# A change to a kernel

A Trainium2 kernel in Tile. Each change is traced through the code before it is run; then its result is given, and at the end why.

## The inputs

From the reference program:

~~~python
D_MODEL = 1024
BATCH = 1
SEQ = 4096
DEPTH = 2
DEC_BATCH = 1
DEC_SEQ = 64
PAST_LEN = 256
CHUNK = 64
N_A = DEPTH // 2
N_B = DEPTH - N_A
D_CONV = D_MODEL
CONV_WIDTH = 31
N_HEADS = 16
N_KV_HEADS = 2
GROUP = N_HEADS // N_KV_HEADS
HEAD_DIM = 64
ATTN_DIM = N_HEADS * HEAD_DIM
KV_DIM = N_KV_HEADS * HEAD_DIM
WINDOW = 128
WINDOW_CHUNKS = WINDOW // CHUNK
EPS = 1e-6
NEG_INF = -1e30
kernel_name = 'streaming_conformer_swa_sink_yoco'
_drawn_inputs = setup_inputs
def setup_inputs(seed: int = 0) -> dict:
    key = jax.random.key(seed)
    ks = jax.random.split(key, 24)
    f32 = jnp.float32
    def nrm(k, shape, scale):
        return jax.random.normal(k, shape, f32) * scale
    rows = min(WINDOW, PAST_LEN)
    return {
        'x_prompt': nrm(ks[0], (BATCH, SEQ, D_MODEL), 1.0),
        'x_sample': nrm(ks[1], (DEC_BATCH, DEC_SEQ, D_MODEL), 1.0),
        'state_conv': nrm(ks[2], (N_A, DEC_BATCH, CONV_WIDTH - 1, D_CONV), 0.5),
        'cache_k': nrm(ks[3], (DEC_BATCH, rows, N_KV_HEADS, HEAD_DIM), 1.0),
        'cache_v': nrm(ks[4], (DEC_BATCH, rows, N_KV_HEADS, HEAD_DIM), 1.0),
        'a_pre_g': 1.0 + nrm(ks[5], (N_A, D_MODEL), 0.05),
        'a_w_in': nrm(ks[6], (N_A, D_MODEL, 3 * D_CONV), D_MODEL ** -0.5),
        'a_b_in': nrm(ks[7], (N_A, 3 * D_CONV), 0.02),
        'a_w_dw': nrm(ks[8], (N_A, CONV_WIDTH, D_CONV), CONV_WIDTH ** -0.5),
        'a_b_dw': nrm(ks[9], (N_A, D_CONV), 0.02),
        'a_ln_g': 1.0 + nrm(ks[10], (N_A, D_CONV), 0.05),
        'a_ln_b': nrm(ks[11], (N_A, D_CONV), 0.02),
        'a_w_out': nrm(ks[12], (N_A, D_CONV, D_MODEL), D_CONV ** -0.5),
        'a_b_out': nrm(ks[13], (N_A, D_MODEL), 0.02),
        'a_post_g': 1.0 + nrm(ks[14], (N_A, D_MODEL), 0.05),
        'kv_g': 1.0 + nrm(ks[15], (D_MODEL,), 0.05),
        'w_kv': nrm(ks[16], (D_MODEL, 2 * KV_DIM), D_MODEL ** -0.5),
        'b_pre_g': 1.0 + nrm(ks[17], (N_B, D_MODEL), 0.05),
        'b_w_in': nrm(ks[18], (N_B, D_MODEL, 2 * ATTN_DIM), D_MODEL ** -0.5),
        'b_sinks': nrm(ks[19], (N_B, N_HEADS), 0.5),
        'b_w_out': nrm(ks[20], (N_B, ATTN_DIM, D_MODEL), ATTN_DIM ** -0.5),
        'b_post_g': 1.0 + nrm(ks[21], (N_B, D_MODEL), 0.05),
    }
def setup_inputs(seed=0):
    import zlib
    import numpy as np
    out = dict(_drawn_inputs(seed))
    spreads = {}
    factors = {'a_ln_b': 2.735, 'b_sinks': 3.232}
    for name, (base, spread) in spreads.items():
        noise = np.random.default_rng([zlib.crc32(name.encode()), seed]).standard_normal(out[name].shape)
        drawn = base * np.exp(spread * noise) if base else spread * noise
        out[name] = __import__('jax').numpy.asarray(drawn.astype(out[name].dtype))
    for name, factor in factors.items():
        out[name] = (out[name] * factor).astype(out[name].dtype)
    return out
~~~

## The kernel

This version passes the check below. Parts that the changes do not touch are left out, as marked.

~~~python
from collections import deque
from contextlib import ExitStack
import numpy as np
import concourse.bass as bass
import concourse.tile as tile
from concourse import mybir
from concourse.masks import make_identity
from concourse._compat import with_exitstack
F16 = mybir.dt.float16
F32 = mybir.dt.float32
AF = mybir.ActivationFunctionType
ALU = mybir.AluOpType
PSUM = bass.MemoryType.PSUM
DRAM = bass.MemoryType.DRAM
P = 128
D = 1024
KB = D // P
G4 = P // 4
GF = D // 4
W31 = 31
HALO = W31 - 1
CH = 64
NH = 16
HD = 64
WIN = 128
EPS = 1e-6
SX = 16.0
SW = 64.0
SP = SX * SW
SQ = 4.0
SN = 512.0
TA = 512
TB = 256
KH = KB // 2
HN = 512
NSLOT = 13
POOL_TAPS = 11
SPLIT_FIRST = ("ps_gl_0_0", "ps_a_0_0", "ps_gl_1_0", "ps_a_1_0")
# ... lines 39 to 44 stand in the diff
LA_TAIL = ((), (-3,), (), (-2,), (), (-1,), (), ())
OA_TAIL = (1, 1, 1, 1, 1, 1, 1, 1)
LA_ORDER = (
    ("load", 6), ("loadg", 2), ("var", 3), ("sum1", 5), ("gate", 1), ("low", 1), ("center", 4), ("yadd", -1),
    ("silu", 2), ("sum2", 4), ("half0", 0), ("bcast", 3), ("yout", -1), ("mean", 5), ("half1", 0),
)
EARLY_D = 5.0
TAIL_D = 0.5
TAIL_P = 5.2
EARLY_P = 10.0
PER = 9.7
SHARE = (0.2, 0.1, 0.2, 0.1, 0.2, 0.2)
G_AT = 2
R_DW, R_DWB, R_LG, R_LB, R_BIN, R_HIST = 0, 31, 32, 33, 34, 37
NROW = R_HIST + HALO
@with_exitstack
def tile_streaming_conformer(
    ctx: ExitStack,
    tc: tile.TileContext,
    ins: dict,
    outs: list,
):
    nc = tc.nc
    x_p = ins["x_prompt"][0]
    x_s = ins["x_sample"][0]
    y_p, y_s, cv_p, cv_s, ck_p, cvv_p, ck_s, cvv_s = outs
    y_p, y_s = y_p[0], y_s[0]
    SEQ = x_p.shape[0]
    NS = x_s.shape[0]
    NT = SEQ + NS
    cpool = ctx.enter_context(tc.tile_pool(name="const", bufs=1))
    wpool = ctx.enter_context(tc.tile_pool(name="weights", bufs=1))
    dpool = ctx.enter_context(tc.tile_pool(name="scratch", bufs=1, space=DRAM))
    pst = ctx.enter_context(tc.tile_pool(name="ps", bufs=2, space=PSUM))
    def ps_mm(shape, name):
        return pst.tile(shape, F32, tag="mm", name=name, bufs=3)
    pcv, pacc = {}, {}
    def ps_cv(shape, name):
        return pcv["pool"].tile(shape, F32, tag="cv", name=name)
    def ps_s2(shape, name):
        return pst.tile(shape, F32, tag="s2", name=name, bufs=1)
    def blocks(sizes):
        out = []
        t = 0
        for n in sizes:
            out.append((t, n, x_p, y_p, t, False))
            t += n
        assert t == SEQ
        return out, (SEQ, NS, x_s, y_s, 0, True)
    ident = cpool.tile([P, P], F32, name="ident")
    make_identity(nc, ident)
    neghalf = cpool.tile([P, 1], F32, name="neghalf")
    nc.gpsimd.memset(neghalf, -0.5)
    gsc = cpool.tile([P, 3, KB], F32, name="gsc")
    fold = cpool.tile([P, P], F32, name="fold")
    c_scr = dpool.tile([KB, P, NT], F32, name="c_scr")
    g_scr = dpool.tile([KB, P, NT], F32, name="g_scr")
    u_scr = dpool.tile([KB, P, HALO + CH], F32, name="u_scr")
    x1_scr = dpool.tile([NT, D], F32, name="x1_scr")
    def slot(shape, dt, name):
        return wpool.tile(shape, dt, tag="w", name=name, bufs=NSLOT)
    class Weight:
        def __init__(self, name):
            self.t = [[slot([P, 2, KH, HN], F16, f"{name}_{k}{n}") for n in range(2)] for k in range(2)]
        def at(self, z, kb, c0, cn):
            return self.t[kb // KH][c0 // HN][:, z, kb % KH, c0 % HN : c0 % HN + cn]
    class Narrow:
        def __init__(self, name):
            self.t = slot([P, 2, KB, 2 * P], F16, name)
        def at(self, z, kb, c0, cn):
            return self.t[:, z, kb, c0 : c0 + cn]
    w_a = Weight("w_a")
    w_gl = Weight("w_gl")
    w_gt = Weight("w_gt")
    def split_weight(dst, src, st, kbs, c0, cn, dc0, gain, pool_hi=False, now=True, quads=False):
        if quads:
            src_v = src.rearrange("(g kb c) n -> g c kb n", g=4, c=G4)
            for g in range(4):
                nc.sync.dma_start(
                    out=st[g * G4 : g * G4 + G4], in_=src_v[g, :, kbs[0] : kbs[0] + len(kbs), c0 : c0 + cn]
# ... lines 125 to 128 left out
        def split():
            for i, kb in enumerate(kbs):
# ... lines 131 to 135 left out
                else:
                    nc.scalar.activation(hi, st[:, i, :], AF.Copy, scale=sc)
# ... lines 138 to 173 left out
    def transpose_x(xh, n, hi, lo, half, name):
        ps = pst.tile([P, 4, P], F32, tag="tr", name=f"pst_{name}_{half}")
# ... lines 176 to 181 left out
    wk = ctx.enter_context(tc.tile_pool(name="wk", bufs=1))
# ... lines 183 to 187 left out
    wdw = pt[:, :, R_DW : R_DW + W31]
    def big(shape, dt, name):
        return wk.tile(shape, dt, tag="big", name=name, bufs=6)
    def quad(shape, dt, name):
        return wk.tile(shape, dt, tag="quad", name=name, bufs=8)
    ltiles = [(i * P, P, x_p, i * P) for i in range(SEQ // P)]
    ltiles.append((SEQ, NS, x_s, 0))
# ... lines 195 to 200 left out
    L = [dict(t=t) for t in ltiles]
    def ln_load(ti):
        t0, n, _, _ = L[ti]["t"]
        L[ti]["c"] = c = quad([P, KB, P], F32, f"c_{ti}")
        nc.sync.dma_start(out=c[:, :, :n], in_=c_scr[:, :, t0 : t0 + n].rearrange("k p t -> p k t"))
    def ln_loadg(ti):
        t0, n, _, _ = L[ti]["t"]
        L[ti]["g"] = g = (big if ti < 2 else quad)([P, KB, P], F32, f"g_{ti}")
        nc.sync.dma_start(out=g[:, :, :n], in_=g_scr[:, :, t0 : t0 + n].rearrange("k p t -> p k t"))
# ... lines 210 to 212 left out
    def ln_mean(ti):
        n = L[ti]["t"][1]
        L[ti]["mu"] = mu = pst.tile([P, 512], F32, tag="tr", name=f"mu_{ti}")
# ... lines 216 to 245 left out
    def ln_silu(ti):
# ... lines 247 to 252 left out
        for kb in range(KB):
            nc.scalar.activation(
                c[:, kb, :n], c[:, kb, :n], AF.Silu,
                scale=pt[:, kb, R_LG : R_LG + 1], bias=pt[:, kb, R_LB : R_LB + 1],
            )
    def ln_gate(ti):
# ... lines 259 to 262 left out
        nc.scalar.activation(hl[:, 0, :, :n], cc, AF.Copy, scale=SX)
# ... lines 264 to 294 left out
    def out_half(h):
        def run(ti):
            t0, n, xsrc, s0 = L[ti]["t"]
# ... lines 298 to 315 left out
    def y_add(ti):
# ... lines 317 to 319 left out
        for h in range(2):
            hs = slice(h * 512, h * 512 + 512)
            nc.vector.tensor_tensor(out=dst[h], in0=L[ti]["ps"][h], in1=rowv["bo"][:n, hs], op=ALU.add)
            nc.scalar.activation(
                L[ti]["hl"][:n, 0, 4 * h : 4 * h + 4], dst[h].rearrange("p (k t) -> p k t", k=4),
                AF.Square, scale=1.0 / SP, accum_out=ssq[:n, h : h + 1],
# ... lines 326 to 331 left out
    def y_out(ti):
        t0, n, _, _ = L[ti]["t"]
# ... lines 334 to 340 left out
        nc.sync.dma_start(out=x1_scr[t0 : t0 + n, :], in_=x[:n])
    def y_add_sb(ti):
# ... lines 343 to 346 left out
            nc.vector.tensor_tensor(out=y[:n, hs], in0=L[ti]["ps"][h], in1=rowv["bo"][:n, hs], op=ALU.add)
        junk = L[ti]["hl"][:n, 0]
        ssq = tn.tile([P, 1], F32, tag="ssqy", name=f"sy_{ti}", bufs=4)
        nc.scalar.activation(
            junk, y[:n].rearrange("p (k t) -> p k t", k=KB), AF.Square, scale=1.0 / SP, accum_out=ssq[:n]
        )
        L[ti]["r"] = rstd_of(tn, ssq[:n], n, 1.0 / D, EPS, f"ry_{ti}")
    def y_out_sb(ti):
        t0, n, _, _ = L[ti]["t"]
# ... lines 356 to 360 left out
        nc.sync.dma_start(out=x1_scr[t0 : t0 + n, :], in_=x[:n])
# ... lines 362 to 366 left out
    with ExitStack() as ph:
        pa = ph.enter_context(tc.tile_pool(name="pa", bufs=2, reuse_waits="tile"))
# ... lines 369 to 371 left out
        halo_s = pt[:, :, R_HIST : R_HIST + HALO]
        sizes = [TA] * (SEQ // TA)
        bl, sb = blocks(sizes)
        bl.append(sb)
        SB = len(bl) - 1
        def in_jobs(b):
            t0, T, xsrc, _, s0, samp = bl[b]
            hT = []
            def alloc():
# ... lines 381 to 383 left out
                else:
                    hT.extend((big if b % 3 == 1 else quad)([P, 4, TA], F16, f"hT_{b}_{q}") for q in range(4))
            def mk(i):
# ... lines 387 to 389 left out
                def load():
                    if b == 1:
                        tag = ("pacc", "pacc", "cout", "prod")[i]
                        box["x"] = pa.tile([P, TC], F32, tag=tag, name=f"x_{b}_{i}", bufs=1 + (i < 2))
# ... lines 394 to 396 left out
                def norm():
                    ssq = tn.tile([P, 1], F32, tag="ssqx", name=f"ssq_{b}_{i}", bufs=4)
                    junk = pa.tile([P, D], F16, tag="sig", name=f"junk_{b}_{i}")
                    nc.scalar.activation(junk[:n], box["x"][:n], AF.Square, scale=1.0 / SX, accum_out=ssq[:n])
                    box["r"] = rstd_of(tn, ssq[:n], n, 1.0 / D, EPS / (SX * SX), f"r_{b}_{i}")
                def scale():
# ... lines 403 to 405 left out
                    else:
                        nc.scalar.activation(x, x, AF.Copy, scale=box["r"][:n, 0:1])
                def tr(half):
                    def run():
                        if not hT:
                            alloc()
                        transpose_x(box["x"], n, hT[half][:, :, tk], hT[2 + half][:, :, tk], half, f"a{b}_{i}")
                    return run
                return load, norm, (scale, tr(0), tr(1))
            loads, norms, trs = zip(*(mk(i) for i in range((T + P - 1) // P)))
            return hT, loads, norms, trs
        hT, loads, norms, trs = in_jobs(0)
        apg = big([1, D], F32, "apg")
        nc.sync.dma_start(out=apg, in_=ins["a_pre_g"])
        loads[0]()
        ps = pst.tile([P, 4, P], F32, tag="tr", name="pst_apg")
        for kb in range(KB):
            nc.tensor.transpose(ps[:, 0, kb : kb + 1], apg[:, kb * P : (kb + 1) * P], ident[:1, :1])
        nc.vector.tensor_scalar_mul(gsc[:, 0, :], ps[:, 0, :KB], SW)
        nc.vector.memset(halo_p, 0.0)
        def load_params():
            rows = quad([NROW, D], F32, "rows")
            def row(r, n, src):
                nc.sync.dma_start(out=rows[r : r + n, :], in_=src)
            row(R_BIN, 3, ins["a_b_in"][0].rearrange("(r n) -> r n", r=3))
            row(R_DW, W31, ins["a_w_dw"][0])
            row(R_DWB, 1, ins["a_b_dw"])
            row(R_LG, 1, ins["a_ln_g"])
            row(R_LB, 1, ins["a_ln_b"])
            row(R_HIST, HALO, ins["state_conv"][0, 0])
            for half in range(2):
                ps = pst.tile([P, 4, P], F32, tag="tr", name=f"pst_rows_{half}")
                for k in range(4):
                    kb = half * 4 + k
                    nc.tensor.transpose(
                        ps[:, k, :NROW], rows[:NROW, kb * P : (kb + 1) * P], ident[:NROW, :NROW]
                    )
                nc.vector.tensor_copy(pt[:, half * 4 : half * 4 + 4, :], ps[:, :, :NROW])
            nc.vector.tensor_scalar_mul(ba, pt[:, :, R_BIN], SP)
            nc.vector.tensor_scalar_mul(wdw, wdw, 1.0 / SP)
            nc.vector.tensor_scalar_mul(halo_s, halo_s, SP)
        def load_gains():
            rows = big([G4, 4 * G4], F32, "gains")
            gr = rows[:, 0 : 2 * G4]
            nc.sync.dma_start(out=gr[:, :G4], in_=ins["kv_g"].rearrange("(q c) -> q c", c=G4))
            nc.sync.dma_start(out=gr[:, G4:], in_=ins["b_pre_g"][0].rearrange("(q c) -> q c", c=G4))
            gt = rows[:, 2 * G4 : 4 * G4]
            nc.vector.transpose(gt, gr)
            gt = gt.rearrange("c (i g b) -> c i g b", i=2, g=4)
            for g in range(4):
                nc.vector.tensor_scalar_mul(gsc[g * G4 : g * G4 + G4, 1:3, :], gt[:, :, g, :], SW)
        a_w = ins["a_w_in"][0]
        def load_wa(dst, base, c0, cn):
            step = 1024 // cn
            for k0 in range(0, KB, step):
                st = big([P, step, cn], F32, "wst")
                split_weight(dst, a_w, st, list(range(k0, k0 + step)), base + c0, cn, c0, 0, True)
        def fetch_wa(dst, base, c0, cn):
            st = quad([P, KB, cn], F32, "wst")
            return split_weight(dst, a_w, st, list(range(KB)), base + c0, cn, c0, 0, True, False)
        def proj(hT, w, col, T, name):
            ps = ps_mm([P, TA], name)
            o = ps[:, :T]
            wts = [(w.at(0, kb, col, P), w.at(1, kb, col, P)) for kb in range(KB)]
            step = P * 2 if name in SPLIT_FIRST else T
            for c0 in range(0, T, step):
                cs = slice(c0, c0 + step)
                mov = [(hT[kb // 4][:, kb % 4, cs], hT[2 + kb // 4][:, kb % 4, cs]) for kb in range(KB)]
                mm3(ps[:, cs], wts, mov)
            return o
        def state_out(dst, halos):
            st = big([HALO, D], F32, "st_out")
            for half in range(2):
                ps = pst.tile([P, 4, P], F32, tag="tr", name=f"pst_st_{half}")
                for k in range(4):
                    nc.tensor.transpose(ps[:HALO, k, :], halos[:, half * 4 + k, :], ident)
                nc.scalar.activation(
                    st[:, half * 512 : half * 512 + 512],
                    ps[:HALO].rearrange("p a b -> p (a b)"),
                    AF.Copy,
                    scale=1.0 / SP,
                )
            nc.sync.dma_start(out=dst, in_=st)
        dq, pq = deque(), deque()
        credit = {"d": 0.0, "p": 0.0}
# ... lines 491 to 498 stand in the diff
            def prod(k):
                def run():
                    if k == 0:
                        while clock["pacc"] >= 2:
                            force()
                        clock["pacc"] += 1
                        box["pacc"] = pa.tile([P, TC], F32, tag="pacc", name=f"pacc_{b}_{j}")
                    if k == 0:
                        dst = box["pacc"]
                    else:
                        clock["prod"] += 1
                        z = clock["prod"] % 3
# ... lines 511 to 517 stand in the diff
                    )
                    pacc = box["pacc"]
                    if k > 0:
                        nc.gpsimd.tensor_tensor(out=pacc[:, :T], in0=pacc[:, :T], in1=dst[:, :T], op=ALU.add)
                    if k == POOL_TAPS - 1:
                        box["ready"] = clock["slot"] + LAG
                return run
            def seed():
# ... lines 526 to 544 stand in the diff
            for k in range(POOL_TAPS):
                pq.append((cp if k else 0.0, prod(k), None))
            dq.append((0.0, seed, None))
            for k in range(POOL_TAPS + 1, W31):
                dq.append((cd, tap(k), None))
            dq.append((cd, join, box))
        def conv_s_steps(half):
            box = {}
            ks = slice(4 * half, 4 * half + 4)
            def load():
                us = box["us"] = sm.tile([P, 4, HALO + CH], F32, tag="s4", name=f"us_{half}", bufs=2)
                nc.sync.dma_start(out=us, in_=u_scr[ks].rearrange("k p t -> p k t"))
                box["acc"] = ps_s2([P, 4, CH], f"acc_s{half}")
            def tap(k):
                def run():
                    pr = sm.tile([P, 4, CH], F32, tag="s4", name=f"prs_{half}_{k}", bufs=2)
                    nc.gpsimd.tensor_tensor(
                        out=pr, in0=box["us"][:, :, k : k + CH],
                        in1=wdw[:, ks, k : k + 1].to_broadcast([P, 4, CH]), op=ALU.mult,
                    )
                    acc = box["acc"]
                    last = k == W31 - 1
                    dst = pr if last else acc
                    src = acc if k else pt[:, ks, R_DWB : R_DWB + 1].to_broadcast([P, 4, CH])
                    nc.vector.tensor_tensor(out=dst, in0=src, in1=pr, op=ALU.add)
                    if last:
                        nc.sync.dma_start(out=c_scr[ks, :, SEQ : SEQ + CH].rearrange("k p t -> p k t"), in_=dst)
                return run
            return [load] + [tap(k) for k in range(W31)]
        def pump(q, key, amount):
            credit[key] += amount
            while q and credit[key] > 0:
                cost, run, box = q[0]
                if box is not None and box.get("ready", 1 << 30) > clock["slot"]:
                    break
                q.popleft()
                run()
                credit[key] -= cost
            credit[key] = min(credit[key], 3.0)
        def force():
            cost, run, box = dq[0]
            if box is not None and box.get("ready") is None:
                pq.popleft()[1]()
            else:
                dq.popleft()
                run()
        def gate_slot(b, hT, j):
            t0, T = bl[b][:2]
            ps = proj(hT, w_gt, j * P, T, f"ps_gt_{b}_{j}")
            sg = pa.tile([P, TA], F32, tag="sig", name=f"sg_{b}_{j}")
            nc.scalar.activation(
                sg[:, :T], ps, AF.Silu, scale=1.0 / SP, bias=pt[:, j, R_BIN + 2 : R_BIN + 3]
            )
            nc.sync.dma_start(out=g_scr[j, :, t0 : t0 + T], in_=sg[:, :T])
        hT1, loads1, norms1, trs1 = in_jobs(1)
        def prep(norm, steps):
            norm()
            for fn in steps:
                fn()
        loads[1]()
        gl0 = fetch_wa(w_gl, D, 0, 128)
        loads[2]()
        a0 = fetch_wa(w_a, 0, 0, 128)
        prep(norms[0], trs[0])
        gl0()
        prep(norms[1], trs[1])
        loads[3]()
        prep(norms[2], trs[2])
        a0()
        prep(norms[3], trs[3])
        gl1 = fetch_wa(w_gl, D, 128, 128)
        load_params()
        a1 = fetch_wa(w_a, 0, 128, 128)
        gl1()
        a1()
        for i in range(4):
            loads1[i]()
        for i in range(4):
            prep(norms1[i], trs1[i])
        wjobs = {}
        for g in range(4):
            wjobs.setdefault(6 * g + 1, []).append(lambda g=g: load_wa(w_gt, 2 * D, 256 * g, 256))
            if g < 3:
                wjobs.setdefault(12 * g + 7, []).append(lambda g=g: load_wa(w_gl, D, 256 * (g + 1), 256))
                wjobs.setdefault(12 * g + 8, []).append(lambda g=g: load_wa(w_a, 0, 256 * (g + 1), 256))
        def order(p):
            out = []
# ... lines 632 to 642 stand in the diff
        sjobs = deque()
        def glu_slot(b, hT, j):
            t0, T, _, _, _, samp = bl[b]
            halo = halo_s if samp else halo_p
            ps = proj(hT, w_a, j * P, T, f"ps_a_{b}_{j}")
            o = HALO
            if samp:
                u = tn.tile([P, HALO + CH], F32, tag="us", name=f"us_{j}")
            elif b % 2 == 0:
                while clock["u"] >= 4:
                    force()
                clock["u"] += 1
                u = ubox[j] = pa.tile([P, HALO + TC], F32, tag="u", name=f"u_{b}_{j}", bufs=4)
            else:
                u = ubox[j]
                o += TA
            if o == HALO:
                nc.scalar.copy(u[:, :HALO], halo[:, j, :])
            nc.vector.scalar_tensor_tensor(
                out=u[:, o : o + T],
                in0=ps,
                scalar=ba[:, j : j + 1],
                in1=sigs[b][:, :T],
                op0=ALU.add,
                op1=ALU.mult,
            )
            if samp:
                nc.scalar.copy(halo[:, j, :], u[:, CH:])
# ... lines 671 to 677 stand in the diff
            sig = sigs[b] = pa.tile([P, TA], F32, tag="sig", name=f"sig_{b}_{j}")
            nc.scalar.activation(
                sig[:, :T], ps, AF.Sigmoid, scale=1.0 / SP, bias=pt[:, j, R_BIN + 1 : R_BIN + 2]
            )
        sigs, ubox = {}, {}
        NP = SB // 2
        sets = {0: hT, 1: hT1}
        late_prep = []
# ... lines 686 to 692 stand in the diff
                a_, b_ = in_jobs(2 * p + 2), in_jobs(2 * p + 3)
                sets[2 * p + 2], sets[2 * p + 3] = a_[0], b_[0]
# ... lines 695 to 712 stand in the diff
            for m, (kind, half, j) in enumerate(order(p)):
                b = 2 * p + half
                both = b == SAMP_AT
                if p == 0:
                    for fn in wjobs.get(m, []):
                        fn()
                late = kind == "gt" and b == SB - 1
                if late:
                    tail.append((b, sets[b], j))
                elif kind == "gl":
                    sig_slot(b, sets[b], j)
                elif kind == "a":
                    glu_slot(b, sets[b], j)
                    if both:
                        sig_slot(SB, hTs, j)
                        glu_slot(SB, hTs, j)
                else:
                    gate_slot(b, sets[b], j)
                    if both:
                        gate_slot(SB, hTs, j)
                for fn in sched.get(m, []):
                    fn()
                if p + 1 == NP and m in LA_LAST:
                    la_iter(LA_LAST[m], la_fns)
                if not late:
                    clock["slot"] += 1
                    pump(pq, "p", SLOT)
                    pump(dq, "d", SLOT - (0.8 if kind == "a" else 0.2))
                if sjobs and not late:
                    sjobs.popleft()()
            if p == SAMP_AT // 2:
                state_out(cv_s[0, 0], halo_s)
                sjobs.extend(conv_s_steps(0) + conv_s_steps(1))
        state_out(cv_p[0, 0], halo_p)
        while sjobs:
            sjobs.popleft()()
        w_oa = Weight("w_oa")
        oaj = deque((c0, k0) for c0 in (0, 512) for k0 in range(0, KB, 2))
        def w_oa_job():
            c0, k0 = oaj.popleft()
            st = big([P, 2, 512], F32, "wst")
            split_weight(w_oa, ins["a_w_out"][0], st, [k0, k0 + 1], c0, 512, c0, None)
        ec = [slot([P, 2, D], F32, f"early_{z}") for z in range(4)]
        load_rows(ec[0][:, 0, :], ec[0][:, 1, :])
        rowv["early"] = ec
        for q_, args in enumerate(tail):
            for ti in LA_TAIL[q_] if q_ < len(LA_TAIL) else ():
                la_iter(ti, la_fns)
            for _ in range(OA_TAIL[q_] if q_ < len(OA_TAIL) else 0):
                if oaj:
                    w_oa_job()
            gate_slot(*args)
            clock["slot"] += 1
            pump(pq, "p", TAIL_P)
            pump(dq, "d", TAIL_D)
        while oaj:
            w_oa_job()
        for ti in range(EARLY):
            la_iter(ti, la_fns)
            clock["slot"] += 2
            pump(pq, "p", EARLY_P)
            pump(dq, "d", EARLY_D)
        pump(pq, "p", 1e9)
        clock["slot"] += LAG
        pump(dq, "d", 1e9)
    pcv["pool"] = ctx.enter_context(tc.tile_pool(name="pcv", bufs=2, space=PSUM))
    bb, sb = blocks([TB] * (SEQ // TB))
    bb.append(sb)
    nb = len(bb)
    h_scr = dpool.tile([nb, 4, P, KB * TB], F16, name="h_scr")
    q_scr = dpool.tile([nb, 2, 2, P, 2, 4, P], F16, name="q_scr")
    k_scr = dpool.tile([2, P, SEQ], F16, name="k_scr")
    v_scr = dpool.tile([SEQ, 2, P], F16, name="v_scr")
    wg_scr = dpool.tile([2, P, 2, KH, HN], F16, name="wg_scr")
    wob_scr = dpool.tile([4, P, 2, KH, HN], F16, name="wob_scr")
    k_scs = dpool.tile([2, P, WIN + CH], F16, name="k_scs")
    v_scs = dpool.tile([WIN + CH, 2, P], F16, name="v_scs")
    fv = fold.rearrange("p (g c) -> p g c", g=4)
    iv = ident.rearrange("p (g c) -> p g c", g=4)
    nc.gpsimd.tensor_tensor(out=fv[:, 0:2], in0=iv[:, 0:2], in1=iv[:, 2:4], op=ALU.add)
    nc.gpsimd.tensor_tensor(out=fv[:, 0], in0=fv[:, 0], in1=fv[:, 1], op=ALU.add)
    nc.gpsimd.tensor_scalar(fv[:, 0], fv[:, 0], scalar1=1.0 / D, scalar2=None, op0=ALU.mult)
    for g in range(1, 4):
        nc.gpsimd.tensor_copy(fv[:, g], fv[:, 0])
    gq = cpool.tile([P, 4, KB], F32, name="gq")
    for j in range(4):
        nc.gpsimd.tensor_scalar(gq[:, j], gsc[:, 2], scalar1=2.0**j, scalar2=None, op0=ALU.mult)
    OPS = ("A11", "S1", "S2", "A12", "S3", "A22", "S4")
    def queued():
        es = ExitStack()
        for e in (nc.scalar, nc.vector, nc.gpsimd):
            seen = (x for x in reversed(nc.cur_bb.bb.instructions) if x.engine == e.engine)
            es.enter_context(tc.issue_after(next(seen)))
        return es
    def strassen_chunk(pool, dst, names, base, i, hc):
        HC = HN // 2
        box = {}
        def load():
            box["st"] = st = pool.tile([P, 2, 2, HC], F32, tag="st", name="wst", bufs=1)
            src = ins["b_w_in"][0].rearrange("(g h kb c) n -> g c h kb n", g=4, h=2, c=G4)
            for g in range(4):
                for h in range(2):
                    s2 = src[g, :, h, i, base : base + D].rearrange("c (m n) -> c m n", m=2)
                    nc.sync.dma_start(
                        out=st[g * G4 : g * G4 + G4, h], in_=s2[:, :, hc * HC : hc * HC + HC]
                    )
        def comp():
            st = box["st"]
            for h in range(2):
                k = KH * h + i
                if base:
                    nc.scalar.activation(st[:, h], st[:, h], AF.Copy, scale=gsc[:, 2, k : k + 1])
                    continue
                for m in range(HC // P):
                    j = hc * (HC // P) + m
                    w = st[:, h, :, m * P : m * P + P]
                    nc.scalar.activation(w, w, AF.Copy, scale=gq[:, j, k : k + 1])
# ... lines 830 to 854 left out
    def sprod(ps, w, rhs, first, last):
        for j in range(KH):
            for kb in range(KH):
                for wz, rz in ((0, 0), (0, 1), (1, 0)):
                    nc.tensor.matmul(
                        ps[:, j, :], w[:, wz, kb, j * P : j * P + P], rhs(rz, kb),
                        start=first and j + kb + wz + rz == 0,
                        stop=last and j == KH - 1 and kb == KH - 1 and wz == 1,
                        skip_group_check=True,
                    )
    def strassen(w, h, t, tmp, out, nm):
        def bl(kh, th):
# ... lines 867 to 870 left out
        def cp(name, src):
            X[name] = tmp(f"{name}_{nm}", name)
            nc.scalar.copy(X[name], src)
        def p1():
            X["X"] = ps_mm([P, KH, P], f"sx_{nm}")
            sprod(X["X"], w["A11"], bl(0, 0), True, False)
            cp("P1", X["X"])
        def p5():
            X["Z"] = ps_cz([P, KH, P], f"sz_{nm}")
# ... lines 880 to 883 left out
        def p2():
            X["W"] = ps_mm([P, KH, P], f"sw_{nm}")
            sprod(X["W"], w["A12"], bl(1, 0), True, True)
# ... lines 887 to 894 left out
        def p3():
            sprod(X["Z"], w["S4"], bl(1, 1), False, True)
# ... lines 897 to 899 left out
    def load_x1(b):
        t0, T, _, _, _, _ = bb[b]
        xs = []
        for i in range((T + P - 1) // P):
            n = min(P, T - i * P)
            x = big([P, 4, GF], F32, f"x1_{b}_{i}")
            src = x1_scr[t0 + i * P : t0 + i * P + n, :].rearrange("(j r) (g f) -> g r j f", r=G4, g=4)
            for g in range(4):
                nc.sync.dma_start(out=x[g * G4 : g * G4 + G4, : n // G4], in_=src[g])
            xs.append({"x": x})
        return xs
    def prep_x1(b, xs):
        t0, T, _, _, _, samp = bb[b]
# ... lines 913 to 915 left out
        for i in range((T + P - 1) // P):
            n = min(P, T - i * P)
            box = xs[i]
            def norm(i=i, n=n, box=box):
                x, nj = box["x"], n // G4
                ssq = tn.tile([P, 4], F32, tag="ssqx4", name=f"ssqx_{b}_{i}")
                for j in range(nj):
                    nc.scalar.activation(
                        hT[1][:, 2 * j : 2 * j + 2, i * P : i * P + P], x[:, j].rearrange("p (k t) -> p k t", k=2),
                        AF.Square, scale=1.0 / SX, accum_out=ssq[:, j : j + 1],
                    )
                tot = pst.tile([P, 4, P], F32, tag="tr", name=f"tot_{b}_{i}")
# ... lines 928 to 935 left out
            def tr(half, i=i, n=n, box=box):
# ... lines 937 to 939 left out
                ps = pst.tile([P, 2, GF], F32, tag="tr", name=f"pst_b{b}_{i}_{half}")
                xt = x[:, 2 * half : 2 * half + 2].rearrange("p j (k t) -> p (j k t)", t=G4)
                xt = xt.rearrange("p (k t) -> p k t", k=KB)
                for j in range(2):
                    nc.scalar.activation(
                        ps[:, j], x[:, 2 * half + j], AF.Copy, scale=box["r"][:, 2 * half + j : 2 * half + j + 1]
# ... lines 946 to 951 left out
            steps += [norm, lambda tr=tr: tr(0), lambda tr=tr: tr(1)]
# ... lines 953 to 1017 left out
    def proj_qkv(b, ht, pool):
        t0, T, _, _, _, samp = bb[b]
        hT, tT = ht
        mov = [(hT[0][:, kb, :T], hT[1][:, kb, :T]) for kb in range(KB)]
        def put_k(src, n, scale, dst, name):
            o = pool.tile([P, 2, TB], F16, tag="ko", name=name, bufs=1)
            nc.scalar.activation(o[:, 0, :n], src, AF.Copy, scale=scale)
            nc.vector.scalar_tensor_tensor(
                out=o[:, 1, :n], in0=src, scalar=scale, in1=o[:, 0, :n], op0=ALU.mult, op1=ALU.subtract
            )
            nc.sync.dma_start(out=dst.rearrange("z p t -> p z t"), in_=o[:, :, :n])
        def put_v(src, n, scale, dst, name):
            o = pool.tile([P, 2, P], F16, tag="vo", name=name)
            nc.scalar.activation(o[:n, 0], src, AF.Copy, scale=scale)
            nc.vector.scalar_tensor_tensor(
                out=o[:n, 1], in0=src, scalar=scale, in1=o[:n, 0], op0=ALU.mult, op1=ALU.subtract
            )
            nc.sync.dma_start(out=dst, in_=o[:n])
        def k_job():
            if samp:
                ck = big([P, D], F32, "cache_k")
                nc.sync.dma_start(out=ck[:, :P], in_=ins["cache_k"][0].rearrange("t k d -> t (k d)"))
                psk = pst.tile([P, 4, P], F32, tag="tr", name="ps_ck")
# ... lines 1041 to 1048 left out
            put_k(ps[:, :T], T, 1.0 / SP, k_scs[:, :, WIN:] if samp else k_scr[:, :, t0 : t0 + T], f"ko_{b}")
        def v_job(i):
            n = min(P, T - i * P)
            last = samp or t0 + i * P + n == SEQ
            ps = ps_cv([P, 2 * P], f"psv_{b}_{i}")
            wts = [(hT[0][:, kb, i * P : i * P + n], hT[1][:, kb, i * P : i * P + n]) for kb in range(KB)]
            lo = 0 if last else P
            mv = [(w_kv.at(0, kb, lo, 2 * P - lo), w_kv.at(1, kb, lo, 2 * P - lo)) for kb in range(KB)]
            mm3(ps[:n, lo : 2 * P], wts, mv)
            put_v(ps[:n, P:], n, SX / SP, v_scs[WIN:] if samp else v_scr[t0 + i * P : t0 + i * P + n], f"vo_{b}_{i}")
            if last:
                kv = big([P, D], F32, f"kvo_{b}")
                nc.scalar.activation(kv[:n, : 2 * P], ps[:n], AF.Copy, scale=1.0 / SP)
# ... lines 1062 to 1066 left out
        def put_q(kv, th, src):
# ... lines 1068 to 1071 left out
            scale = SQ * 2.0 ** (4 * kv) / 8.0 / SP
            nc.scalar.activation(zh, src, AF.Copy, scale=scale)
            nc.vector.scalar_tensor_tensor(out=zl, in0=src, scalar=scale, in1=zh, op0=ALU.mult, op1=ALU.subtract)
            zq[kv, th] = True
            if samp:
                for z, t in enumerate((zh, zl)):
                    nc.sync.dma_start(out=q_scr[b, kv, z, :, 0, :, :n], in_=t)
            elif (kv, 1 - th) in zq:
                for z, t in enumerate(zq[kv]):
# ... lines 1081 to 1098 left out
    with ExitStack() as ph:
# ... lines 1100 to 1119 left out
        for ti in range(EARLY, len(L) + 1):
# ... lines 1121 to 1133 left out
            elif wjobs:
                load, comp = wjobs.popleft()
                load()
                wnext.append(comp)
        assert not wjobs and not wnext
    main_w.close()
    stp = ctx.enter_context(tc.tile_pool(name="stp", bufs=1))
    CT = {}
    HT = {}
    def gate_load(b):
        t0, T, _, _, _, samp = bb[b]
        h, t = HT[b] = [], []
        if True:
            for z in range(2):
# ... lines 1148 to 1150 left out
                h.append(a)
            for z in range(1 if samp else 2):
# ... lines 1153 to 1160 left out
                t.append(a)
    def gate_jobs(b):
        t0, T, _, _, _, samp = bb[b]
        gts = CT.setdefault(b, {})["gts"] = {}
        h, t = HT[b]
        def put(nh, i, src, n):
# ... lines 1167 to 1169 left out
            nc.scalar.activation(go, src, AF.Tanh, scale=0.5 / SP)
# ... lines 1171 to 1183 left out
        jobs = [(2.75, fn) for fn in strassen(wg, h, t, tmp, out, f"g{b}")]
        if b + 1 < nb:
            jobs.append((0.0, lambda: gate_load(b + 1)))
# ... lines 1187 to 1189 left out
    bias = stp.tile([P, 3 * CH], F32, tag="bias", name="bias", bufs=1)
    nc.sync.dma_start(out=bias, in_=ins["alibi"])
# ... lines 1192 to 1209 left out
    def load_att(b):
        t0, T, _, _, _, samp = bb[b]
# ... lines 1212 to 1235 left out
        c0, a0 = (0, 0) if samp else (max(0, t0 - P), P if b == 0 else 0)
        c1 = WIN + CH if samp else t0 + T
# ... lines 1238 to 1246 left out
        else:
            for i in range(T // P):
                load_v((b, i), v_scr[t0 + i * P : t0 + i * P + P], P)
        CT.setdefault(b, {}).update(qs=qs, ks=ks)
    with ExitStack() as ph:
# ... lines 1252 to 1256 left out
        def put_w_ob(g, k):
# ... lines 1258 to 1261 left out
            def comp():
                w = p3.tile([P, 2, HN], F16, tag="wow", name=f"wobs_{g}_{k}", bufs=1)
                nc.scalar.activation(w[:, 0], box["st"], AF.Copy, scale=SW)
# ... lines 1265 to 1274 left out
        for q_, b in enumerate(order3):
# ... lines 1276 to 1289 left out
            if q_ + 2 < nb:
                x1n.append(load_x1(order3[q_ + 2]))
# ... lines 1292 to 1294 left out
            for js, at in ((ojobs, 0), (gjobs, G_AT)):
                if js and q_ >= at:
                    load, comp = js.popleft()
                    load()
                    wnext.append(comp)
# ... lines 1300 to 1304 left out
        for z, nm in enumerate(OPS[5:]):
            nc.sync.dma_start(out=wg[nm], in_=wg_scr[z])
    w_ob = Weight("w_ob")
    with ExitStack() as ph:
# ... lines 1309 to 1313 left out
        def att_scores(b, i, kv):
            ctx_b = CT[b]
            t0, T, _, _, _, samp = bb[b]
# ... lines 1317 to 1319 left out
            first = (not samp) and t0 + i * P == 0
            nm = f"{b}_{i}_{kv}"
            pbuf = pb.tile([P, 4, 6 * CH], F32, tag="p", name=f"p_{nm}")
            mx = pb.tile([P, 2, 4], F32, tag="mx", name=f"mx_{nm}")
# ... lines 1324 to 1326 left out
            u = U[b, i, kv] = dict(n=n, npar=npar, first=first, samp=samp, nm=nm, pbuf=pbuf, a=slice(0, npar))
            def score(par, t2):
# ... lines 1329 to 1331 left out
                ps = ps_cv([P, 2, 3 * CH], f"sc_{nm}_{par}_{t2}")
# ... lines 1333 to 1338 left out
                for tt in range(2):
                    t = 2 * t2 + tt
                    nc.vector.tensor_tensor_reduce(
                        out=pbuf[:, t, par * 192 + lo : par * 192 + 192],
                        in0=ps[:, tt, :nk],
                        in1=bias[:, lo:],
                        scale=1.0,
# ... lines 1346 to 1350 left out
            def stats():
                st = u["st"] = pb.tile([P, 5, 2, 4], F32, tag="st", name=f"st_{nm}")
# ... lines 1353 to 1361 left out
                for par in range(npar):
                    for t in range(4):
                        pp = pbuf[:, t, par * 192 + lo_of[par] : par * 192 + 192]
                        nc.scalar.activation(
                            pp, pp, AF.Exp, scale=2.0 ** -(kv * 4 + t) / SQ, bias=st[:, 1, par, t : t + 1],
# ... lines 1367 to 1372 left out
        def att_probs(b, i, kv):
            u = U[b, i, kv]
            n, npar, first, samp, nm, pbuf, st, a = (
                u[z] for z in ("n", "npar", "first", "samp", "nm", "pbuf", "st", "a")
# ... lines 1377 to 1385 left out
            if not first:
                kinds.append((0, 0, P, 0))
            if samp or first:
                kinds.append((1, P, CH, 0))
            else:
                kinds.append((1, P, P, 0))
            if npar == 2:
                kinds.append((2, 2 * P, P, 0))
            pts = {}
            for kind, c0, w, _ in kinds:
                ps = pst.tile([P, 4, P], F32, tag="tr", name=f"ptr_{nm}_{kind}")
                for t in range(4):
                    nc.tensor.transpose(ps[:w, t, :], pbuf[:, t, c0 : c0 + w], ident)
                pT = pb.tile([P, 2, 4, P], F16, tag="pT", name=f"pT_{nm}_{kind}", bufs=3)
# ... lines 1400 to 1409 left out
        def att_values(b, i, kv):
            u = U[b, i, kv]
            npar, first, samp, nm, pts = (u[z] for z in ("npar", "first", "samp", "nm", "pts"))
            prev = vt.get((b, i - 1)) if (i > 0 or samp) else vt.get((b - 1, 1))
            cur = vt[(b, i)]
            po = ps_s2([P, 4, P], f"pv_{nm}")
            vs = slice(kv * HD, kv * HD + HD)
            for par in reversed(range(npar)):
                mms = []
                full = (0, prev) if par == 0 else (2, cur)
                if full[0] in pts:
                    pT, v = pts[full[0]], full[1]
                    for ph_, vh in ((1, 0), (0, 0), (0, 1)):
                        mms.append((v[:, 0, vh, vs], pT[:, ph_]))
                if par == 0 or not first:
                    v = cur if par == 0 else prev
                    for vh in range(2):
                        mms.append((v[:, 1 + par, vh, vs], pts[1][:, par]))
                for q_, (w, m) in enumerate(mms):
# ... lines 1429 to 1432 left out
        def att_out(b, i, kv):
# ... lines 1434 to 1439 left out
            gt = CT[b]["gts"][i][:, kv, :, :n]
            hi = ogT[:, 0, kv * 4 : kv * 4 + 4, :n]
            lo_ = ogT[:, 1, kv * 4 : kv * 4 + 4, :n]
            nc.vector.scalar_tensor_tensor(
                out=src, in0=src, scalar=1.0 / (2.0 * SP * SN), in1=gt, op0=ALU.mult, op1=ALU.mult
# ... lines 1445 to 1447 left out
        def y_jobs(b, i):
            t0, T, _, ydst, s0, _ = bb[b]
            n = min(P, T - i * P)
            box = {}
            def half(h):
                ogT = OG[b, i]
                if h == 0:
                    box["x"] = x = big([P, D], F32, f"x1r_{b}_{i}")
                    nc.sync.dma_start(out=x[:n], in_=x1_scr[t0 + i * P : t0 + i * P + n, :])
# ... lines 1457 to 1460 left out
                def done(g, ps):
                    gs = slice(g * 512, g * 512 + 512)
                    nc.scalar.activation(
                        box["y"][:n, gs], ps, AF.Square, scale=1.0 / SP, accum_out=box["ssq"][:n, g : g + 1]
# ... lines 1465 to 1495 left out
        def filler(us):
            bal["c"] += us
            while fill and bal["c"] > 0:
                cost, _, fn = fill.popleft()
                fn()
                bal["c"] -= cost
            bal["c"] = min(bal["c"], 0.0)
        def force(key):
            while any(k == key for _, k, _ in fill):
                _, _, fn = fill.popleft()
                fn()
        units = [(b, i, kv) for b in range(nb) for i in range((bb[b][1] + P - 1) // P) for kv in range(2)]
        sc, stats = att_scores(*units[0])
        for fn in sc:
            fn()
        stats()
        for _, fn in gate_jobs(0):
            fn()
# ... lines 1514 to 1516 left out
        for k, (b, i, kv) in enumerate(units):
# ... lines 1518 to 1520 left out
            if ui == 0 and b + 1 < nb:
                load_att(b + 1)
                fill.extend((c, (b + 1, "g"), fn) for c, fn in gate_jobs(b + 1))
# ... lines 1524 to 1548 left out
            if kv == 1:
                yj = [(c, (b, "y"), fn) for c, fn in y_jobs(b, i)]
# ... lines 1551 to 1558 left out
def kernel(**inputs):
# ... lines 1560 to 1579 left out
    outs = [
        nc.dram_tensor(f"out_{i}", s, F32, kind="ExternalOutput").ap() for i, s in enumerate(shapes)
# ... lines 1582 to 1586 left out
~~~

## The check

Each version is built for the chip and then run in the instruction-level simulator with its race detector on. The run must end, and the outputs must be finite and agree with the reference within bounds. A version can fail by a data race, a semaphore race, a deadlock, NaN or inf, wrong values, a read of memory that it has not written, or a refusal by the build. The simulator fills memory that was never written with NaN and refuses most reads of bytes that still belong to an earlier tile. Tile gives a tile its slot at its first write; tiles of one tag take their slots in the order in which the code first writes them, while other ready work may be reordered; a deadlock over slots is found when the kernel is built.

## Change 1, to the kernel above

~~~diff
--- before.py
+++ after.py
@@ -39,6 +39,7 @@
 END_F = 0.7
 SAMP_AT = 2
 TC = 2 * TA
+HALVES = 2
 EARLY = 10
 Y_SB = 10
 LA_LAST = {36: -6, 39: -5, 43: -4}
@@ -491,8 +492,8 @@
         clock = {"slot": 0, "pacc": 0, "u": 0, "prod": 0}
         prods = slot([P, 2, TC], F32, "prods")
         LAG = 2
-        def conv_jobs(b, j, u, T):
-            t0 = bl[2 * b][0]
+        def conv_jobs(b, j, u, o, T, last):
+            t0 = bl[2 * b][0] + o
             cd = (T + 124) / 960.0
             cp = (2.5 * T + 190) / 1200.0
             box = {}
@@ -511,7 +512,7 @@
                         dst = prods[:, z] if z < 2 else pa.tile([P, TC], F32, tag="prod", name=f"pr_{b}_{j}_{k}", bufs=1)
                     nc.scalar.activation(
                         dst[:, :T],
-                        u[:, k : k + T],
+                        u[:, o + k : o + k + T],
                         AF.Identity,
                         scale=wdw[:, j, k : k + 1],
                         bias=pt[:, j, R_DWB : R_DWB + 1] if k == 0 else 0.0,
@@ -526,19 +527,19 @@
                 box["acc"] = pac.tile([P, TC], F32, tag="acc", name=f"acc_{b}_{j}")
                 k = POOL_TAPS
                 nc.scalar.activation(
-                    box["acc"][:, :T], u[:, k : k + T], AF.Identity, scale=wdw[:, j, k : k + 1], bias=0.0
+                    box["acc"][:, :T], u[:, o + k : o + k + T], AF.Identity, scale=wdw[:, j, k : k + 1], bias=0.0
                 )
             def tap(k):
                 def run():
                     acc = box["acc"]
                     nc.vector.scalar_tensor_tensor(
-                        out=acc[:, :T], in0=u[:, k : k + T], scalar=wdw[:, j, k : k + 1], in1=acc[:, :T],
+                        out=acc[:, :T], in0=u[:, o + k : o + k + T], scalar=wdw[:, j, k : k + 1], in1=acc[:, :T],
                         op0=ALU.mult, op1=ALU.add,
                     )
                 return run
             def join():
                 clock["pacc"] -= 1
-                clock["u"] -= 1
+                clock["u"] -= last
                 out = pa.tile([P, TC], F32, tag="cout", name=f"c_{b}_{j}", bufs=1)
                 nc.vector.tensor_tensor(out=out[:, :T], in0=box["acc"][:, :T], in1=box["pacc"][:, :T], op=ALU.add)
                 nc.sync.dma_start(out=c_scr[j, :, t0 : t0 + T], in_=out[:, :T])
@@ -632,11 +633,13 @@
             if not p:
                 out = [(k, 0, j) for j in range(2) for k in ("gl", "a")] + [("gt", 0, j) for j in range(2)]
                 out += [(k, 1, j) for j in range(2) for k in ("gl", "a")] + [("gt", 0, j) for j in range(2, 4)]
-            for j in range(0 if p else 2, KB):
+            for j in range(0 if p else 2, KB - 2):
                 A, B = [("gl", 0, j), ("a", 0, j)], [("gl", 1, j), ("a", 1, j)]
                 h = j // 4
                 gts = [("gt", h, 2 * (j % 4) + z) for z in range(2)]
                 out += A + gts + B if p and not h else A + B + gts
+            out += [(k, 0, j) for j in range(KB - 2, KB) for k in ("gl", "a")] + [("gt", 1, j) for j in range(4, 6)]
+            out += [(k, 1, j) for j in range(KB - 2, KB) for k in ("gl", "a")] + [("gt", 1, j) for j in range(6, 8)]
             return out
         SLOT = 24 * 0.2158
         tail = []
@@ -671,7 +674,12 @@
                 nc.sync.dma_start(out=u_scr[j], in_=u)
             elif b % 2:
                 nc.scalar.copy(halo[:, j, :], u[:, TC:])
-                conv_jobs(b // 2, j, u, TC)
+                if b == 1 and j < HALVES:
+                    conv_jobs(0, j, u, TA, TA, True)
+                else:
+                    conv_jobs(b // 2, j, u, 0, TC, True)
+            elif b == 0 and j < HALVES:
+                conv_jobs(0, j, u, 0, TA, False)
         def sig_slot(b, hT, j):
             T = bl[b][1]
             ps = proj(hT, w_gl, j * P, T, f"ps_gl_{b}_{j}")
@@ -686,7 +694,7 @@
         for p in range(NP):
             sched = {}
             if late_prep:
-                for z, fn in zip((0, 0, 0, 1, 1, 1), late_prep):
+                for z, fn in zip((0, 0, 1, 1), late_prep):
                     sched.setdefault(z, []).append(fn)
                 late_prep = []
             if p + 1 < NP:
@@ -695,18 +703,20 @@
                 for i in range(4):
                     for z, fn in zip((10, 13, 15, 16, 16), (a_[1][i], a_[2][i]) + a_[3][i]):
                         sched.setdefault(z + 6 * i, []).append(fn)
-                for z, i in ((39, 0), (41, 1)):
+                for i, z in enumerate((33, 35, 43, 45)):
                     sched.setdefault(z, []).append(b_[1][i])
-                for i in range(2):
-                    for fn in (b_[2][i],) + b_[3][i]:
-                        sched.setdefault(44 + i, []).append(fn)
-                    sched.setdefault(45 + i, []).append(b_[1][2 + i])
-                for fn in (b_[2][2],) + b_[3][2]:
-                    sched.setdefault(47, []).append(fn)
-                late_prep = [b_[2][3], *b_[3][3]]
+                for i, z in enumerate((36, 37, 45, 46)):
+                    sched.setdefault(z, []).append(b_[2][i])
+                for i, z in enumerate((40, 41, 46, 47)):
+                    for fn in b_[3][i][:1]:
+                        sched.setdefault(z, []).append(fn)
+                for i, z in enumerate((42, 43)):
+                    for fn in b_[3][i][1:]:
+                        sched.setdefault(z, []).append(fn)
+                late_prep = [*b_[3][2][1:], *b_[3][3][1:]]
             if p == 0:
                 hTs, l, nm, tr = in_jobs(SB)
-                for z, fn in zip((36, 37, 38, 38, 38), (l[0], nm[0]) + tr[0]):
+                for z, fn in zip((29, 30, 32, 32, 32), (l[0], nm[0]) + tr[0]):
                     sched.setdefault(z, []).append(fn)
             if p == 1:
                 load_gains()
~~~

### Trace

1. The hunks in order.
 - `HALVES = 2` is a new constant.
 - `conv_jobs` gains `o` and `last`, and `t0` shifts by `o`.
 - The product, the seed and the taps read `u` at `o + k`; `join` subtracts `last` from `clock["u"]`.
 - `order(p)` puts both half-0 pairs of j=6,7 before the half-1 pairs.
 - `glu_slot` issues two 512-column jobs for j=0,1 of pair 0 (tags pacc, acc, prod, cout).
 - `late_prep` goes from slots `(0, 0, 0, 1, 1, 1)` to `(0, 0, 1, 1)`.
 - Loads, norms, scales and transposes of the odd block move (x tiles, hT tiles, tags sig and tr).
 - The sample block's prep moves from 36..38 to 29..32.

2. Column ranges. The first half has o=0, T=512, and its last tap reads u[:, 30:542]. Block 0 writes 0:30 and 30:542, so every byte is written. The second half has o=512, and its last tap reads 542:1054, where 1054 = HALO+TC; block 1 wrote 542:1054. Output goes to c_scr columns 0:512 and 512:1024. Bounds and values hold.

3. Does block 1's write to `u` clash with first-half taps still queued? The write covers 542:1054 and those taps stop at 541. The ranges are disjoint.

4. Counters. Each job adds 1 to `clock["pacc"]` at k=0 and takes 1 off in `join`. `clock["u"]` rises once per u tile and falls once, since the first half passes False. At (a,0,7), u6 is not yet queued, but a count of 4 leaves three others with queued joins, so `force()` finds work. In a nested force, the older job's products have already left `pq` in order, so its `ready` is set and the join runs.

5. Order. For p=0 the count is 12 + 4*6 + 12 = 48; for p>0 it is 36 + 12 = 48. The last twelve slots are 36..39 gl/a half 0, 40,41 gt, 42..45 gl/a half 1, 46,47 gt. Each half gets eight gt entries. `w_gl` columns for j=6,7 are loaded at m=31 and `w_a` at 32, with first use at 36 and 37. Each `a` still directly follows its own `gl`, so `sigs[b]` is the right tile. A norm's junk plus one live sig fits two sig buffers.

6. Odd-block prep inside a pair: loads at 33,35,43,45; norms at 36,37,45,46; scales at 40,41,46,47; transposes at 42,43 for i=0,1. Every norm follows its load and every scale its norm; at 45 the loads are appended before the norms. hT_3 is first written at m=42 in quad. hT_0 is last read at 39, so its four quads come free beside hT_2's four. The late transposes at m=0,1 precede the first half-1 slot, m=4. Data order is sound.

7. Which tag holds x for blocks other than 1? The `else` of `load` is left out. In pair 1 the quads hold hT_2 and hT_3, eight of eight. hT_5 takes over hT_2's four while hT_3 is still read to the end of the pair, so x_5 cannot sit in quad. `big` has six buffers and fits an x tile of [P, D]. The reading below takes x as `big`; the line itself is unseen.

8. Does the sample's move fill `big` in pair 0? At m=31 the holders are hT_1 (4), x_2_3 (loaded 28, transposed 34) and x_8_0 (loaded 29, transposed 32): six. The `wst` of `load_wa` is written next and must wait. The x transposes need neither `wst` nor its weights, and a waiting `wst` DMA holds no PSUM, so ready work may pass it and free a slot. This one costs only time.

9. The same question at the end of pair 1. Here a_ is block 4, and 4 % 3 == 1 puts hT_4 in `big`: four buffers, read throughout pair 2. b_ is block 5, with hT_5 in quad. x_5_2 is loaded at 43 and x_5_3 at 45. `late_prep = [*b_[3][2][1:], *b_[3][3][1:]]` leaves the transposes of both for pair 2, m=0 and 1. Before the change only i=3 was late, so `big` held 4 + 1 = 5. Now it holds 6 of 6.

10. Between the pairs stands `if p == SAMP_AT // 2: state_out(cv_s[0, 0], halo_s)`, that is, after p=1. It asks for `st = big([HALO, D], F32, "st_out")`, a seventh tile. Before the change this was the sixth and fitted. Its first write is the scalar activation out of `pst_st_0`.

11. Can the late transposes pass it, as in step 8? `state_out` first writes `pst_st_0` and then `pst_st_1` by `nc.tensor.transpose`, both with tag "tr". The pool is `tile_pool(name="ps", bufs=2, space=PSUM)`, so tr has two slots. Each is held until its activation has written `st`, which has no slot. `transpose_x` for x_5_2 needs a third "tr" tile. Tiles of one tag are first written in code order, so it comes after both and finds none free.

12. The ring closes: `st` waits for x_5_2 or x_5_3; those wait for their transposes; the transposes wait for a tr slot; both tr slots wait for `st`. Could hT_4 free a slot instead? Its readers run to m=38 of pair 2. At m=4 `gl` of half 1 needs hT_5 complete, which needs the late transposes. "mm" tiles too are first written in order, so later half-0 projections stay behind that one. hT_4 cannot be released.

13. Remaining places. At the end of pair 2, hT_6 is quad and hT_7 big; x_7_2 and x_7_3 make six, and no `state_out` follows there. `LA_LAST` slots in the last pair see hT_6 free earlier than before. New operands are the same activations and vector ops at other offsets, legal in the same memories.

14. Weighing. The convolution split is consistent in range, count and destination. The one fault is the slot cycle around `state_out` after pair 1, caused by holding two x tiles across the pair boundary. It does not depend on timing, since tag order fixes it, and it would be found while building. The reservation is the unseen tag of x. The forecast is a deadlock.

Verdict before the run: it deadlocks (chance of passing: 13 in 100).

### Result

The version deadlocked.

~~~text
DeadlockException: Deadlock detected!
Tile early_0_8914 (needed by I-8918, InstDMACopy from kernel.py::291) is waiting for a slot of tag 'w' of pool 'weights' (bufs=13); all of that tag's slots are held by prods_126, w_a_00_79, w_a_01_80, w_a_10_81, w_a_11_82, w_gl_00_83, w_gl_01_84, w_gl_10_85, w_gl_11_86, w_gt_00_87, w_gt_01_88, w_gt_10_89, w_gt_11_90.
Tile st_out_5260 (needed by I-5266, InstActivation from kernel.py::483) is waiting for a slot of tag 'big' of pool 'wk' (bufs=6); all of that tag's slots are held by hT_4_0_3656, hT_4_1_3657, hT_4_2_3658, hT_4_3_3659, x_5_2_5062, x_5_3_5161.
Tile pst_a5_2_0_5301 (needed by I-5302, InstMatmult from kernel.py::179) is waiting for a slot of tag 'tr' of pool 'ps' (bufs=2); all of that tag's slots are held by pst_st_0_5261, pst_st_1_5267.
Tile u_4_4_6361 (needed by I-6362, InstTensorCopy from kernel.py::663) is waiting for a slot of tag 'u' of pool 'pa' (bufs=4); all of that tag's slots are held by u_4_0_5358, u_4_1_5611, u_4_2_5846, u_4_3_6106.
If the tiles on a line above must be live at the same time, raise bufs= for their tag or give some of them another tag.
  line 1593, in kernel: with _tile.TileContext(nc, schedule_with_timeline_sim=True) as tc:
~~~

## Trying a fix

Steps 9 to 12 found it: `st_out_5260` is the seventh `big` tile after `hT_4_0` to `hT_4_3`, `x_5_2` and `x_5_3`; `pst_a5_2_0_5301` waits behind `pst_st_0` and `pst_st_1`. One x tile must be finished before `state_out`.

~~~diff
--- before.py
+++ after.py
@@ -711,8 +711,8 @@
                     for fn in b_[3][i][:1]:
                         sched.setdefault(z, []).append(fn)
-                for i, z in enumerate((42, 43)):
+                for i, z in enumerate((42, 43, 47)):
                     for fn in b_[3][i][1:]:
                         sched.setdefault(z, []).append(fn)
-                late_prep = [*b_[3][2][1:], *b_[3][3][1:]]
+                late_prep = [*b_[3][3][1:]]
             if p == 0:
                 hTs, l, nm, tr = in_jobs(SB)
~~~

The transposes of x_5_2 now come at slot 47, after its scale at 46 and before `pst_st_0`. At `state_out`, `big` then counts four hT_4 tiles, x_5_3 and `st_out`: six of six. hT_5 already has its slots, so no new tile is asked for. The `u` and `early` lines should clear as consequences. The remaining risk is a fault later in the kernel that this deadlock hid, likely around the last pair or in left-out lines. Chance of passing: 85 in 100.

The patched version passed the check.

The run confirms that the patch cures the deadlock in the build and that the outputs agree; the patched version was not run on a chip. It gives up deferring `x_5_2`'s transposes, and the same deferral after pairs 0 and 2. "One x tile must be finished before `state_out`" is too strong: a seventh `big` slot, or another tag with a free slot for `st_out`, would also break the ring, given room for it; neither was tried. Each edited line was not tested alone.

## Why change 1 failed

The rule is that tiles of one tag are first written in code order, as the check states. A later tile cannot overtake an earlier one of its tag, even when its work is what would free the slot that the earlier one waits for.

Before the change only the i=3 tile crossed the pair boundary. One `big` slot was left for the store of the sample's state, so its activations ran and gave the `tr` slots back.

On a chip. The build stops while the instructions are being ordered, so no program exists and nothing reaches a chip.

The trace in hindsight. The forecast was right. Steps 9 to 12 decided it, and the patched version's pass bears them out.

Step 12 has one false count: "Its readers run to m=38 of pair 2". The last twelve slots begin with `gl`, `a` for j=6 and j=7 at 36..39, so the last half-0 reader is at 39, as step 5's own list gives. The ring does not depend on it.

Step 7 rested on the left-out `else` of `load`; the message, which lists the `x_5` tiles under tag `big`, settles it.

To carry over. When a schedule change keeps more tiles live across a loop boundary, count the tag's slots at every helper called there. Then check whether the work that would free them needs another tag, here `tr`, whose slots that helper already holds.
